# Mixed mLSTM and index-selected attention block over prompt and sample tokens

A Trainium2 kernel in Tile, and a series of changes to it. Each change is traced through the code, then its result is given.

The main loop walks the weight tiles of `ORDER`. ACT and DVE split each tile into a high and a low `F32R` part, the PE multiplies both parts with the split input, and `evac(t - 1, prev)` empties the previous tile's PSUM bank before `product(t, side)` starts. In the middle of each product `side` runs the jobs booked for that slot and advances generators (`index`, `attn`, `attn_sample`, `mlstm`, `mlstm_sample`, `k_natural`) by one `yield`. Most full 128 by 128 transposes are made from 32 by 32 DVE block transposes followed by `carry`, which moves the blocks between partition groups on Pool. `qaT`, `kaT` and many tagged slots serve several phases; Tile orders readers and writers from the order in which the code issues them, so slot numbers decide what each reader sees.

## The inputs

The reference program's inputs, by name, type and shape:

~~~text
x_prompt: float32 [1, 256, 1024]
x_sample: float32 [1, 32, 1024]
cache_k: float32 [1, 256, 8, 128]
cache_v: float32 [1, 256, 8, 128]
cache_idx_k: float32 [1, 256, 64]
state_C: float32 [1, 4, 256, 256]
state_n: float32 [1, 4, 256]
state_m: float32 [1, 4]
w_in: float32 [1024, 11856]
b_gates: float32 [8]
a_norm_g: float32 [1024]
w_out_a: float32 [1024, 1024]
w_out_b: float32 [1024, 1024]
w_o: float32 [1024, 1024]
rel_bias: float32 [32, 8]
ln_g: float32 [1024]
ln_b: float32 [1024]
~~~

## The kernel

This version passes the check below. Parts that the changes do not touch are left out, as marked.

~~~python
from collections import defaultdict
from contextlib import ExitStack
import numpy as np
import concourse.bass as bass
import concourse.tile as tile
from concourse import mybir
from concourse._compat import with_exitstack
F32 = mybir.dt.float32
F32R = mybir.dt.float32r
BF = mybir.dt.bfloat16
AF = mybir.ActivationFunctionType
OP = mybir.AluOpType
AX = mybir.AxisListType
PSUM = bass.MemoryType.PSUM
DRAM = bass.MemoryType.DRAM
D = 1024
TP = 256
TS = 32
T = TP + TS
KT = D // 128
AH, AD = 4, 256
BH, BD = 8, 128
IH, ID = 8, 64
CHUNK = 64
WARM = 18
MID = 4
FIRST = 5
LEAD = T + 128 * FIRST
CALM = 8
PAST = 256
ALPHA = 2.0 ** 0.25
LN_EPS = 1e-5
HEAD_EPS = 1e-6
NREL = 416
REL0 = 287
RUNS = (8, 12, 16, 23, 32, 46, 64, 91)
MASK = -1e30
NOT_ADMISSIBLE = -3.0e38
TAKEN = -3.39e38
TAKEN_LIMIT = -3.2e38
SIZES = [("qa", 1024), ("ka", 1024), ("va", 1024), ("oa", 1024), ("za", 1024), ("ia", 4), ("fa", 4),
         ("qb", 1024), ("kb", 1024), ("vb", 1024), ("zb", 1024), ("qi", 512), ("ki", 64), ("wi", 8),
         ("ga", 1024), ("gb", 1024)]
START = {}
_o = 0
for _n, _s in SIZES:
    START[_n] = _o
    _o += _s
def tile_order():
    order = [("sm", 0)] + [("qi", j) for j in range(4)]
    for h in range(BH):
        order += [("qb", h), ("kb", h)]
        if h == 3:
            order += [("vb", j) for j in range(8)]
    for h in range(AH):
        for n in ("qa", "ka"):
            order += [(n, 2 * h), (n, 2 * h + 1)]
    order += [("va", k) for k in range(KT)]
    order += [("zb", j) for j in range(8)]
    for h in range(AH):
        for j in (2 * h, 2 * h + 1):
            order += [("oa", j), ("za", j)]
    for j in range(8):
        order += [("gb", j), ("wb", j)]
    for j in range(8):
        order += [("ga", j), ("wa", j)]
    order += [("wo", k) for k in range(KT)]
    return order
ORDER = tile_order()
NT = len(ORDER)
POS = {t: i for i, t in enumerate(ORDER)}
def ap_of(t, offset, dims):
    return bass.AP(tensor=t.tensor, offset=t.offset + offset, ap=dims)
@with_exitstack
def body(ctx, tc, a, o):
    nc = tc.nc
    pe, act, dve, pool, sp = nc.tensor, nc.scalar, nc.vector, nc.gpsimd, nc.sync
    P = ctx.enter_context(tc.tile_pool(name="keep", bufs=1))
    ps = ctx.enter_context(tc.tile_pool(name="ps", bufs=1, space=PSUM))
    dr = ctx.enter_context(tc.tile_pool(name="dr", bufs=1, space=DRAM))
    ctx.enter_context(tc.manual_schedule())
    def sb(name, shape, dt=F32, tag=None, bufs=1):
        return P.tile(shape, dt, name=name, tag=tag or name, bufs=bufs)
    def bank(name, n=512):
        return ps.tile([128, 512], F32, name=name, tag="side", bufs=6)
    jobs = defaultdict(list)
    procs = []
    def at(slot, fn, *args):
        jobs[slot].append((fn, args))
    def start(slot, gen):
        at(slot, procs.append, gen)
    quads = tuple(slice(32 * i, 32 * i + 32) for i in range(4))
    def carry(out, turned, rows):
        for i in rows:
            for k in range(4):
                pool.tensor_copy(out(quads[k], quads[i]), turned(quads[i], quads[k]))
    store, lazy, masked = {}, {}, []
    stage = {}
    split = {}
    high = set()
    loaded = set()
    def load_tile(t):
        if t >= NT or t in loaded:
            return
        loaded.add(t)
        stage[t] = sb(f"wst{t}", [128, KT * 128], tag="wst", bufs=8)
        sp.dma_start(stage[t], a["w"][:, t - FIRST])
    def pair(name):
        return (sb(f"wh{name}", [128, KT * 128], F32R, tag="wh", bufs=4),
                sb(f"wl{name}", [128, KT * 128], F32R, tag="wl", bufs=4))
    def split_hi(t):
        if t >= NT or t in high:
            return
        load_tile(t)
        split[t] = pair(t)
        act.copy(split[t][0], stage[t])
        high.add(t)
    def split_lo(t):
        if t >= NT:
            return
        wh, wl = split[t]
        dve.tensor_tensor(wl, stage[t], wh.bitcast(F32), OP.subtract)
# ... lines 123 to 127 left out
    def keep_warm(n):
        for _ in range(n):
            pe.matmul(wp[:, :256], lhsT=warm[:, :128], rhs=warm, start=True, stop=True)
# ... lines 131 to 170 left out
    def bias_table():
        r = rtab
        row = dr.tile([8, 384], F32, name="rrow")
        rows = dr.tile([8, 320], F32, name="rrows")
        scr = dr.tile([128, 8, 384], F32, name="rscr")
        scs = dr.tile([TS, 8, 320], F32, name="rscs")
# ... lines 177 to 217 left out
    def evac_small(p):
        sm = early[:, 1632:1920]
        store["sm"] = sm
        act.copy(sm, p[:, :T])
        at(cur[0] + 1, small_parts)
# ... lines 223 to 237 left out
    def index_weights():
        rows = dr.tile([8, T], F32, name="rwi")
# ... lines 240 to 252 left out
    def gates():
# ... lines 254 to 303 left out
        rows = dr.tile([6, 4, T], F32, name="rgate")
# ... lines 305 to 335 left out
    def evac_qi(j, p):
        act.copy(qis[:, j], p[:, TP:T])
        half = (slice(0, 64), slice(64, 128))
        parts = [(e, slice(t0, t1), slice(c, c + t1 - t0))
                 for e, t0, t1, c in ((0, 64, 128, 128), (0, 128, 256, 0), (1, 64, 256, 192))]
        for e, new, c in parts:
            act.copy(qst[half[e], j, c], p[half[e], new])
        for e, new, c in parts:
            own, other = half[e], half[1 - e]
            dve.tensor_tensor(qst[other, j, c], p[own, new], qst[own, j, c].bitcast(F32), OP.subtract)
    def index():
# ... lines 347 to 349 left out
        for j in range(IH // 2):
# ... lines 351 to 369 left out
            if j == 1:
# ... lines 371 to 377 left out
                for par in range(2):
                    dve.tensor_scalar(srel[par], q[par][:, :T], 0.0, ws[:, par:par + 1], op0=OP.max, op1=OP.mult)
                dve.tensor_tensor(srel[0], srel[0], srel[1], OP.add)
            if j == 2:
                act.copy(accs[0:64], srel[0][64:128])
                pool.tensor_tensor(accs[0:64], accs[0:64], srel[0][0:64], OP.add)
            if j == 3:
                act.copy(srel[1][0:32], accs[32:64])
                pool.tensor_tensor(accs[0:32], accs[0:32], srel[1][0:32], OP.add)
            yield
        for i in range(1, 4):
            act.copy(accs[32 * i:32 * i + 32], accs[0:32])
        odd = sb("odd", [128, 384], tag="lg", bufs=3)
        dve.tensor_copy(odd[64:128, 0:128], acc[0:64, 256:384])
        dve.tensor_tensor(acc[64:128, 256:384], acc[64:128, 256:384], odd[64:128, 0:128], OP.add)
        dve.memset(acc[0:64, 192:256], NOT_ADMISSIBLE)
        top = sb("top", [128, 3, 8])
        for r in range(9):
            if r % 2 or r in (2, 4):
                yield
            for i, (w, rows) in enumerate(((acc[:, 256:384], 128), (acc[:, 0:256], 128), (accs, 128))):
                if r == 8 and i < 2:
                    continue
                tt = top[:rows, i]
                dve.max(tt, w)
                dve.match_replace(w, tt, w, TAKEN)
            yield
        bm = store["bm"]
        dve.memset(acc[0:64, 256:256 + 64], TAKEN)
        dve.memset(acc[0:64, 256 + 64:384], NOT_ADMISSIBLE)
        mk = sb("mk", [128, 384], tag="lg", bufs=3)
        mks = srel[0]
        dve.tensor_scalar(mk, acc, TAKEN_LIMIT, MASK, op0=OP.is_gt, op1=OP.mult)
        dve.tensor_scalar(mks, accs, TAKEN_LIMIT, MASK, op0=OP.is_gt, op1=OP.mult)
        dve.tensor_tensor(bms, bms, mks[:, None, :].to_broadcast([128, 2, T]), OP.add)
        masked.append("sample")
        yield
        for h in range(0, 8, 2):
            dve.tensor_tensor(bm[:, h:h + 2], bm[:, h:h + 2], mk[:, None, :].to_broadcast([128, 2, 384]), OP.add)
            masked.extend((h, h + 1))
            yield
    qbT = sb("qbT", [128, 8, T], tag="a1")
    kbT = sb("kbT", [128, 8, T], tag="a2")
    vn = sb("vn", [128, 2, D], tag="a6")
    vs = sb("vs", [128, 2, 128], tag="v1s")
    xs0 = sb("xs0", [128, KT, TS])
    at(10, lambda: sp.dma_start(xs0, a["first"][:, :, TP:T]))
    cv = sb("cv", [128, 2, D], tag="cv")
    obT = qbT
    def load_cache_k():
        lazy["ckT"] = sb("ckT", [128, 8, PAST], tag="a4")
        sp.dma_start(lazy["ckT"], a["cache_k"])
    at(18, load_cache_k)
    at(22, lambda: sp.dma_start(cv, a["cache_v"]))
    scale = float(np.float32(BD ** -0.5))
    def two_parts(name, src, hi_tag, lo_tag, bufs=1):
        hi, lo = (sb(f"{name}{n}", list(src.shape), F32R, tag=t, bufs=bufs) for n, t in (("h", hi_tag), ("l", lo_tag)))
        act.copy(hi, src)
        dve.tensor_tensor(lo, src, hi.bitcast(F32), OP.subtract)
        return hi, lo
    def three(out, lh, ll, rh, rl, first=True, last=True):
        pe.matmul(out, lhsT=lh, rhs=rh, start=first, stop=False)
        pe.matmul(out, lhsT=lh, rhs=rl, start=False, stop=False)
        pe.matmul(out, lhsT=ll, rhs=rh, start=False, stop=last)
    def sample_logits():
        two = range(2)
        lazy["as"] = q = [bank(f"as{g}") for g in two]
        for c, keys in ((slice(0, 256), lazy["ckT"]), (slice(256, T), kbT[:, :, TP:T])):
            for g in two:
                for i in range(4):
                    h = 4 * g + i
                    pe.matmul(q[g][32 * i:32 * i + 32, c], lhsT=qbT[:, h, TP:T], rhs=keys[:, h], start=True, stop=True)
    def attn_sample():
        while "sample" not in masked:
            yield
        two = range(2)
        q = lazy["as"]
        lgs = [sb(f"lgs{g}", [128, 384], tag="lg", bufs=3)[:, :T] for g in two]
        sts = [sb(f"sts{g}", [128, 4], tag="st", bufs=3) for g in two]
        for g in two:
            dve.scalar_tensor_tensor(lgs[g], q[g][:, :T], scale, bms[:, g], op0=OP.mult, op1=OP.add)
            dve.tensor_reduce(sts[g][:, 0:1], lgs[g], axis=AX.X, op=OP.max, negate=True)
        yield
        for lg, st in zip(lgs, sts):
            act.activation(lg, lg, AF.Exp, bias=st[:, 0:1], accum_out=st[:, 2:3])
        yield
        for g in two:
            lg, st = lgs[g], sts[g]
            dve.reciprocal(st[:, 1:2], st[:, 2:3])
            dve.tensor_scalar(lg, lg, st[:, 1:2], None, op0=OP.mult)
            dve.transpose(bms[:, g], lg)
        pts = [sb(f"pst{g}", [128, 384], tag="kw", bufs=2) for g in two]
        for g in two:
            dve.memset(pts[g][:, 256:384], 0.0)
        for g in two:
            pt = pts[g][:, 0:256].rearrange("p (b k) -> p b k", b=2)
            turned = bms[:, g, 0:256].rearrange("p (b k) -> p b k", b=2)
            carry(lambda p, c: pt[p, :, c], lambda p, c: turned[p, :, c], range(4))
            for i in range(4):
                pool.tensor_copy(pts[g][quads[i], 256 + 32 * i:288 + 32 * i], bms[quads[i], g, 256:T])
        yield
        yield
        yield
        yield
        yield
        q = [bank(f"os{g}") for g in two]
        for g in two:
            for b in range(3):
                for i in range(4):
                    c = slice(128 * (4 * g + i), 128 * (4 * g + i) + 128)
                    pe.matmul(q[g][32 * i:32 * i + 32, 0:128],
                              lhsT=pts[g][:, 128 * b + 32 * i:128 * b + 32 * i + 32],
                              rhs=cv[:, b, c] if b < 2 else vs[:, g], start=(b == 0), stop=(b == 2))
        on = [sb(f"on{g}", [128, 128], tag="ba", bufs=2) for g in two]
        for g in two:
            act.copy(on[g], q[g][:, 0:128])
        yield
        p = bank("ost")
        for g in two:
            pe.transpose(p[:, 128 * g:128 * g + 128], on[g], ident)
        act.copy(obT[:, :, TP:T], p[:, 0:256].rearrange("p (h t) -> p h t", h=8))
    def attn(h):
        while h not in masked:
            yield
        bm = store["bm"]
        qh, ql = two_parts(f"q{h}", qbT[:, h, 128:256], "qph", "qpl")
        kh, kl = two_parts(f"k{h}", kbT[:, h, 0:256], "kph", "kpl")
        yield
        q = bank(f"al{h}")
        pe.matmul(q[:, 256:384], lhsT=qbT[:, h, 0:128], rhs=kbT[:, h, 0:128], start=True, stop=True)
        three(q[:, 0:256], qh, ql, kh, kl)
        lg = sb(f"lg{h}", [128, 384], tag="lg", bufs=3)
        st = sb(f"st{h}", [128, 8], tag="st", bufs=3)
        dve.scalar_tensor_tensor(lg, q[:, :384], scale, bm[:, h], op0=OP.mult, op1=OP.add)
        parts = (slice(0, 256), slice(256, 384))
        for i, s in enumerate(parts):
            dve.tensor_reduce(st[:, i:i + 1], lg[:, s], axis=AX.X, op=OP.max, negate=True)
        yield
        for i, s in enumerate(parts):
            act.activation(lg[:, s], lg[:, s], AF.Exp, bias=st[:, i:i + 1], accum_out=st[:, 4 + i:5 + i])
        yield
        dve.reciprocal(st[:, 2:4], st[:, 4:6])
        turned = bm[:, h].rearrange("p (c k) -> p c k", c=3)
        for i, s, c in ((0, parts[0], slice(128, 384)), (1, parts[1], slice(0, 128))):
            dve.tensor_scalar(lg[:, s], lg[:, s], st[:, 2 + i:3 + i], None, op0=OP.mult)
            dve.transpose(bm[:, h, c], lg[:, s])
        ptf = sb(f"pt{h}", [128, 384], tag="kw", bufs=2)
        pt3 = ptf.rearrange("p (c k) -> p c k", c=3)
        carry(lambda p, c: pt3[p, :, c], lambda p, c: turned[p, :, c], range(4))
        yield
        yield
        yield
        vh, vl = two_parts(f"v{h}", vn[:, 0, 128 * h:128 * h + 128], "vph", "vpl")
        pt = ptf[:, 256:384]
        ph, pl = (sb(f"pt{n}{h}", [128, 256], F32R, tag="hn", bufs=2) for n in "hl")
        act.copy(ph, ptf[:, 0:256])
        dve.tensor_tensor(pl, ptf[:, 0:256], ph.bitcast(F32), OP.subtract)
        yield
        c = slice(128 * h, 128 * h + 128)
        q = bank(f"av{h}")
        three(q[:, 0:256], vh, vl, ph, pl, last=False)
        pe.matmul(q[:, 128:256], lhsT=vn[:, 1, c], rhs=pt, start=False, stop=True)
        act.copy(obT[:, h, 0:TP], q[:, 0:TP])
    qaT = sb("qaT", [128, 8, T], tag="a3")
    kaT = sb("kaT", [128, 8, T])
    def load_states():
        lazy["stC"] = sb("stC", [128, 4, 2, 257])
        sp.dma_start(lazy["stC"], a["state_C"])
    def load_state():
        lazy["v1h"] = sb("v1h", [128, AH, 2, 258], F32R, tag="cv")
        lazy["v1l"] = sb("v1l", [128, AH, 2, 258], F32R, tag="v1l")
        pool.memset(lazy["v1h"][:, :, :, 256:258].bitcast(F32), 1.0)
        pool.memset(lazy["v1l"][:, :, :, 256:258].bitcast(F32), 0.0)
    at(POS["zb", 7], load_state)
    at(POS["qa", 6], load_states)
    def mlstm(h):
# ... lines 554 to 558 left out
        GT = lazy["GT"]
# ... lines 560 to 569 left out
        swl = sb(f"swl{h}", [128, 384], F32R, tag="lg", bufs=3)
        act.copy(swh, sw)
        dve.tensor_tensor(swl, sw, swh.bitcast(F32), OP.subtract)
        v1h, v1l = lazy["v1h"][:, h], lazy["v1l"][:, h]
        v = lazy["va"][:, :, 256 * h:256 * h + 256]
        act.copy(v1h[:, :, 0:256], v)
        dve.tensor_tensor(v1l[:, :, 0:256], v, v1h[:, :, 0:256].bitcast(F32), OP.subtract)
        yield
        yield
        num = [bank(f"n{h}{b}") for b in range(2)]
        for lb, c, sb_ in ((0, 0, 0), (1, 128, 0), (1, 256, 1)):
            first, last = sb_ == 0, sb_ == lb
            c = slice(c, c + 128)
            pe.matmul(num[lb][:, :258], lhsT=swh[:, c], rhs=v1h[:, sb_], start=first, stop=False)
            pe.matmul(num[lb][:, :258], lhsT=swh[:, c], rhs=v1l[:, sb_], start=False, stop=False)
            pe.matmul(num[lb][:, :258], lhsT=swl[:, c], rhs=v1h[:, sb_], start=False, stop=last)
        hn = yield from head_norm(h, num, gnat[:, :, 1, h], tag="hn", bufs=2)
        yield
        turned = qaT[:, d, 0:TP] if h < AH - 1 else sb("ht", [128, 2, 256], tag="kw", bufs=2)
        for b in range(2):
            dve.transpose(turned[:, b], hn[:, b])
        turned = turned.rearrange("p b (v k) -> p v b k", v=2)
        hT = hn.rearrange("p v (b k) -> p v b k", b=2)
        carry(lambda p, c: hT[p, :, :, c], lambda p, c: turned[p, :, :, c], range(4))
        for _ in range(4):
            yield
        while "state_done" not in store or cur[0] <= POS["za", 2 * h + 1] + 1:
            yield
        bah, bal = branch_a()
        ba = []
        for vb in range(2):
            ba.append(sb(f"ba{h}{vb}", [128, TP], tag="ba", bufs=2))
            dve.tensor_tensor(ba[vb], hn[:, vb], GT[:, 2 * h + vb, :TP], OP.mult)
        yield
        for vb in range(2):
            j = 2 * h + vb
            act.copy(bah[:, j, :TP], ba[vb])
            dve.tensor_tensor(bal[:, j, :TP], ba[vb], bah[:, j, :TP].bitcast(F32), OP.subtract)
    def k_natural():
        for h in range(AH):
            k = kaT[:, 2 * h:2 * h + 2, 0:TP]
            turned = sb(f"kn{h}", [128, 2, TP], tag="kw", bufs=2)
            for i in range(2):
                dve.transpose(turned[:, i], k[:, i])
            turned = turned.rearrange("p d (b k) -> p b d k", b=2)
            kn = k.rearrange("p b (d k) -> p b d k", d=2)
            for i in range(4):
                carry(lambda p, c: kn[p, :, :, c], lambda p, c: turned[p, :, :, c], (i,))
                yield
    def k_weighted(h):
        if h == 0:
            lazy["kwh"] = sb("kwh", [128, AH, 2, 256], F32R, tag="a1")
            lazy["kwl"] = sb("kwl", [128, AH, 2, 256], F32R, tag="a3")
        kwh, kwl = lazy["kwh"][:, h], lazy["kwl"][:, h]
        for b in range(2):
            k = kaT[:, 2 * h + b, 0:TP]
            act.activation(kwh[:, b], k, AF.Identity, scale=gnat[:, b, 2, h:h + 1])
            dve.scalar_tensor_tensor(kwl[:, b], k, gnat[:, b, 2, h:h + 1], kwh[:, b].bitcast(F32),
                                     op0=OP.mult, op1=OP.subtract)
    def state_prompt(h):
        kwh, kwl, v1h, v1l = (lazy[n][:, h] for n in ("kwh", "kwl", "v1h", "v1l"))
        if h == 0:
            lazy["oc"] = sb("oc_all", [128, AH, 2, 257], tag="a6")
        oc = lazy["oc"][:, h]
        for kd in range(2):
            p = ps.tile([128, 512], F32, name=f"c{h}{kd}", tag="proj", bufs=2)
            k = slice(128 * kd, 128 * kd + 128)
            for b in range(2):
                pe.matmul(p[:, :258], lhsT=kwh[:, b, k], rhs=v1h[:, b], start=(b == 0), stop=False)
                pe.matmul(p[:, :258], lhsT=kwh[:, b, k], rhs=v1l[:, b], start=False, stop=False)
                pe.matmul(p[:, :258], lhsT=kwl[:, b, k], rhs=v1h[:, b], start=False, stop=(b == 1))
            act.copy(oc[:, kd], p[:, :257])
            if h == AH - 1:
                act.dma_start(o["C_prompt"][:, h, kd:kd + 1], oc[:, kd:kd + 1])
        if h < AH - 1:
            act.dma_start(o["C_prompt"][:, h], oc)
    def branch_a():
        if "bah" not in lazy:
            lazy["bah"] = sb("bah", [128, 8, T], F32R, tag="a1")
            lazy["bal"] = sb("bal", [128, 8, T], F32R, tag="a6")
        return lazy["bah"], lazy["bal"]
    def head_norm(h, num, emn, **kw):
        n = len(num)
        bs = sb(f"bs{h}", [128, n, 6], tag="bs", bufs=2)
        ag = sb(f"ag{h}", [128, n, 2], tag="ag", bufs=2)
        dd = sb(f"dd{h}", [128, n, 2], tag="dd", bufs=2)
        hn = sb(f"hn{h}", [128, n, 256], **kw)
        for b in range(n):
            dve.bn_stats(bs[:, b], num[b][:, 0:256])
            dve.tensor_copy(dd[:, b, 0:1], num[b][:, 256:257])
            dve.bn_aggr(ag[:, b], bs[:, b])
        d0, d1 = dd[:, :, 0], dd[:, :, 1]
        dve.scalar_tensor_tensor(d1, d0, -1.0, d0, op0=OP.mult, op1=OP.max)
        dve.tensor_tensor(d1, d1, emn, OP.max)
        dve.tensor_mul(d0, d1, d1)
        dve.scalar_tensor_tensor(d0, d0, HEAD_EPS, ag[:, :, 1], op0=OP.mult, op1=OP.add)
        pool.tensor_tensor(d1, d0, mhalf[:, :n], OP.pow)
        yield
        dve.scalar_tensor_tensor(d0, ag[:, :, 0], -1.0, d1, op0=OP.mult, op1=OP.mult)
        for b in range(n):
            act.activation(hn[:, b], num[b][:, 0:256], AF.Identity, bias=dd[:, b, 0:1], scale=dd[:, b, 1:2])
        return hn
    def sample_scores():
        lazy["ss"] = s = bank("ss")
        for h in range(AH):
            for kd in range(2):
                pe.matmul(s[32 * h:32 * h + 32, 0:TS], lhsT=kaT[:, 2 * h + kd, TP:T], rhs=qaT[:, 2 * h + kd, TP:T],
                          start=(kd == 0), stop=(kd == 1))
    def mlstm_sample():
        stC = lazy["stC"]
        q3 = qaT[:, :, TP:T]
        s = lazy["ss"]
        sw = sb("sws", [128, 128], tag="sw", bufs=2)
        dve.memset(sw, 0.0)
        for h in range(AH):
            dve.tensor_tensor(sw[quads[h], quads[h]], s[quads[h], 0:TS], wms[quads[h]], OP.mult)
        qs = sb("qs", [128, 8, TS])
        for h in range(AH):
            dve.tensor_tensor(qs[:, 2 * h:2 * h + 2], q3[:, 2 * h:2 * h + 2],
                              qscale[:, h:h + 1, :].to_broadcast([128, 2, TS]), OP.mult)
        yield
        yield
        kn, turned = (sb(f"kn_s{i}", [128, 2, 128], tag="ba", bufs=2) for i in range(2))
        for kd in range(2):
            dve.transpose(turned[:, kd].rearrange("p (h t) -> p h t", h=4), kaT[:, kd:8:2, TP:T])
        carry(lambda p, c: kn[p, :, c], lambda p, c: turned[p, :, c], range(4))
        v1 = sb("v1s", [128, 258], tag="v1s")
        dve.memset(v1[:, 256:258], 1.0)
        act.copy(v1[:, 0:256], lazy["vas"])
        yield
        yield
        yield
        num = bank("ns")
        pe.matmul(num[:, :257], lhsT=sw, rhs=v1[:, :257], start=True, stop=False)
        for kd in range(2):
# ... lines 705 to 731 left out
        GT = lazy["GT"]
# ... lines 733 to 737 left out
        yield
        for vb in range(2):
            act.copy(bah[:, vb:8:2, TP:T], ba[:, vb])
            dve.tensor_tensor(bal[:, vb:8:2, TP:T], ba[:, vb], bah[:, vb:8:2, TP:T].bitcast(F32), OP.subtract)
    mhalf = sb("mhalf", [128, 3])
    at(20, lambda: dve.memset(mhalf, -0.5))
    tmp_sig = {}
    def halves(hi, lo, j, v):
        act.copy(lazy[hi][:, j], v)
        dve.tensor_tensor(lazy[lo][:, j], v, lazy[hi][:, j].bitcast(F32), OP.subtract)
    def natural_copies(dst, p):
        for i in (2, 0, 1, 3):
            act.copy(dst[:, i // 2, 512 * (i % 2):512 * (i % 2) + 512], p[i])
    def evac(t, p):
        n, j = ORDER[t]
        if p is None:
            return
        q = None if n == "va" else p[:, :T]
        if n == "sm":
            evac_small(p)
        elif n == "qi":
            evac_qi(j, p)
        elif n == "qb":
            act.copy(qbT[:, j], q)
        elif n == "kb":
            act.copy(kbT[:, j], q)
            if j == BH - 1:
                at(t + 3, lambda: sp.dma_start(o["k"], kbT))
        elif n == "vb":
            act.copy(kaT[:, j], q)
            dve.transpose(qaT[:, j], kaT[:, j])
            if j % 2:
                two = slice(j - 1, j + 1)
                out = vn.rearrange("p b (h k) -> p h b k", h=8)
                turned = qaT[:, :, 0:TP].rearrange("p h (b k) -> p h b k", b=2)
                at(t + 2, carry, lambda p, c: out[p, two, :, c], lambda p, c: turned[p, two, :, c], range(4))
            if j == KT - 1:
                vsh = qaT[:, :, TP:T].rearrange("p (g i) k -> p i g k", g=2)
                at(t + 2, carry, lambda p, c: vs[p, :, c], lambda p, c: vsh[p, c.start // 32], range(4))
                at(t + 9, lambda: sp.dma_start(o["v"][0:TP].rearrange("(b p) c -> p b c", p=128), vn[:, 0:2]))
                for g in range(2):
                    at(t + 9, lambda g=g: sp.dma_start(
                        ap_of(o["v"], TP * D + 512 * g, [[128, 4], [D, TS], [1, 128]]), vs[:, g]))
        elif n == "qa":
            act.copy(qaT[:, j], q)
        elif n == "ka":
            act.mul(kaT[:, j], q, AD ** -0.5)
        elif n == "va":
            if j == KT - 1:
                va = sb("va", [128, 9 * 256], tag="vaT")
                lazy["va"], lazy["vas"] = va[:, 0:2 * D].rearrange("p (b c) -> p b c", b=2), va[:, 2 * D:]
                natural_copies(lazy["va"], p)
                act.copy(lazy["vas"], p[4][:, 0:256])
        elif n == "zb":
            if j == 0:
# ... lines 793 to 816 left out
        elif n == "wa":
# ... lines 818 to 822 left out
            dve.tensor_tensor(sg, q, sg, OP.mult)
            dve.tensor_tensor(sg, sg, lazy["mB"][:, j], OP.add)
            pool.tensor_copy(lazy["mxs"][:, j], sg[:, TP:T])
            halves("mxh", "mxl", j, sg)
    def moving(n):
        if n == "wb":
            return lazy["bbh"], lazy["bbl"]
        if n == "wa":
            return lazy["bah"], lazy["bal"]
        return xh, xl
    def product(t, side):
        n, j = ORDER[t]
        if n == "wo":
            natural(t, 0)
            side()
            natural(t, 1)
            return None
        if n == "va":
            return values(t, n, j, side)
        h, l = moving(n)
        wh, wl = split.pop(t)
        p = out_bank(t)
        for k in range(KT):
            if k == MID:
                side()
            c = slice(128 * k, 128 * k + 128)
            pe.matmul(p[:, :T], lhsT=wh[:, c], rhs=h[:, k], start=(k == 0), stop=False)
            pe.matmul(p[:, :T], lhsT=wh[:, c], rhs=l[:, k], start=False, stop=False)
            pe.matmul(p[:, :T], lhsT=wl[:, c], rhs=h[:, k], start=False, stop=(k == KT - 1))
        return p
    def values(t, n, k, side):
        if k == 0:
            b = [bank(f"{n}p{i}") for i in range(3)]
            lazy["vp"] = b[:2] + [out_bank(t) for _ in range(2)] + b[2:]
        banks = lazy["vp"]
        wh, wl = split.pop(t)
        for i in range(4):
            if i == 2:
                side()
            r = slice(128 * (i // 2), 128 * (i // 2) + 128)
            c = slice(512 * (i % 2), 512 * (i % 2) + 512)
            pe.matmul(banks[i], lhsT=xh[:, k, r], rhs=wh[:, c], start=(k == 0), stop=False)
            pe.matmul(banks[i], lhsT=xh[:, k, r], rhs=wl[:, c], start=False, stop=False)
            pe.matmul(banks[i], lhsT=xl[:, k, r], rhs=wh[:, c], start=False, stop=(k == KT - 1))
        if k % 4 == 3:
            for kk in range(k - 3, k + 1):
                w = stage[t - k + kk].rearrange("p (i c) -> p i c", i=4)
                for i in range(4):
                    pe.matmul(banks[4][32 * i:32 * i + 32, 0:256], lhsT=xs0[:, kk], rhs=w[:, i],
                              start=(kk == 0), stop=(kk == KT - 1))
        if k < KT - 1:
            return None
        sample_scores()
        return banks
    def natural(t, rows, columns=(0, 1)):
        k = t - POS["wo", 0]
        if k == 0:
            lazy["yp", rows] = [bank(f"yn{rows}{c}") for c in range(2 if rows < 2 else 1)]
        wh, wl = split[t]
        h, l = lazy["mxh"], lazy["mxl"]
        first, last = k == 0, k == KT - 1
        three_ = ((h, wh), (h, wl), (l, wh))
        if rows < 2:
            r = slice(128 * rows, 128 * rows + 128)
            for c in columns:
                p = lazy["yp", rows][c]
                c = slice(512 * c, 512 * c + 512)
                for i, (x, w) in enumerate(three_):
                    pe.matmul(p, lhsT=x[:, k, r], rhs=w[:, c], start=first and i == 0, stop=last and i == 2)
            return
        p, = lazy["yp", rows]
        for q in range(4):
            pe.matmul(p[32 * q:32 * q + 32, 0:256], lhsT=lazy["mxs"][:, k], rhs=stage[t][:, 256 * q:256 * q + 256],
                      start=first, stop=last)
    def out_bank(t):
        if t < FIRST:
            return bank(f"pj{t}")
        return ps.tile([128, 512], F32, name=f"pj{t}", tag="proj", bufs=2)
    def first_products():
        p = [out_bank(t) for t in range(FIRST)]
        for k, (wh, wl) in enumerate(leads):
            for tiles in ((0,), (1, 2, 3, 4)) if k == 0 else (range(FIRST),):
                for w, x in ((wh, xh), (wh, xl), (wl, xh)):
                    for t in tiles:
                        new = slice(CHUNK if ORDER[t][0] == "qi" else 0, T)
                        pe.matmul(p[t][:, new], lhsT=w[:, 128 * t:128 * t + 128], rhs=x[:, k, new],
                                  start=(k == 0 and w is wh and x is xh), stop=(k == KT - 1 and w is wl))
        return p
    def load_tail():
        lazy["xn"] = sb("xn", [128, 2, D], tag="vaT")
        sq = sb("sq", [128, 4, 256], tag="stC")
        lazy["zs"], lazy["gs"], lazy["bs"], lazy["xs"] = (sq[:, i] for i in range(4))
        lazy["bst"] = sb("bst", [128, 2, 2, 6], tag="sg", bufs=3)
        lazy["bss"] = sb("bss", [128, 4, 6])
        sp.dma_start(lazy["xn"], a["x_nat"][0:TP].rearrange("(b p) c -> p b c", p=128))
        sp.dma_start(lazy["xs"], ap_of(a["x_nat"], TP * D, [[256, 4], [D, TS], [1, 256]]))
    def load_affine():
        lazy["z"] = sb("z_", [128, 2, D], tag="xl")
        gb = sb("lngb", [128, 2, D], tag="xh")
        lazy["g"], lazy["b"] = gb[:, 0], gb[:, 1]
        for n, src in (("g", "ln_g"), ("b", "ln_b")):
            sp.dma_start(lazy[n], ap_of(a[src], 0, [[0, 128], [1, D]]))
            for q in range(4):
                sp.dma_start(lazy[n + "s"][32 * q:32 * q + 32], ap_of(a[src], 256 * q, [[0, 32], [1, 256]]))
    at(POS["ga", 3], load_tail)
    at(POS["wo", 0], load_affine)
    def statistics(b, r, records):
        mv = sb(f"mv{b}", [128, 2])
        nr = sb(f"nr{b}", [128, 2])
        dve.bn_aggr(mv[r], records)
        dve.tensor_scalar(mv[r, 1:2], mv[r, 1:2], LN_EPS, None, op0=OP.add)
        pool.tensor_tensor(nr[r, 1:2], mv[r, 1:2], mhalf[r, 0:1], OP.pow)
        return mv, nr
    def finish():
        z, zs, bst, bss = lazy["z"], lazy["zs"], lazy["bst"], lazy["bss"]
        g, be = lazy["g"], lazy["b"]
        def residual(b, c):
            half = slice(512 * c, 512 * c + 512)
            dve.scalar_tensor_tensor(z[:, b, half], lazy["xn"][:, b, half], ALPHA, lazy["yp", b][c],
                                     op0=OP.mult, op1=OP.add)
            dve.bn_stats(bst[:, b, c], z[:, b, half])
        def centred(b):
            mv, nr = statistics(b, slice(0, 128), bst[:, b].rearrange("p a b -> p (a b)"))
            dve.scalar_tensor_tensor(z[:, b], z[:, b], mv[:, 0:1], g, op0=OP.subtract, op1=OP.mult)
            return nr[:, 1:2]
        def scaled(b, rs):
            for c in (slice(0, 512), slice(512, 1024)):
                dve.scalar_tensor_tensor(z[:, b, c], z[:, b, c], rs, be[:, c], op0=OP.mult, op1=OP.add)
        def put(b, c):
            c = slice(512 * c, 512 * c + 512)
            sp.dma_start(o["y"][128 * b:128 * b + 128, c], z[:, b, c])
# ... lines 954 to 975 left out
        residual(1, 0)
        dve.scalar_tensor_tensor(zs, zs, nr[:, 0:1], lazy["gs"], op0=OP.subtract, op1=OP.mult)
        dve.scalar_tensor_tensor(zs, zs, nr[:, 1:2], lazy["bs"], op0=OP.mult, op1=OP.add)
        sp.dma_start(ap_of(o["y"], TP * D, [[256, 4], [D, TS], [1, 256]]), zs)
        residual(1, 1)
        rs = centred(1)
        state_prompt(1)
        scaled(1, rs)
        for c in range(2):
            put(1, c)
        for h in range(2, AH):
            state_prompt(h)
    start(FIRST + 3, index())
    s0 = POS["kb", 7] + 4
    at(s0 - 3, sample_logits)
    start(s0 - 2, attn_sample())
    for h in range(BH):
        start(s0 + 2 + (5 * h) // 2, attn(h))
    for h in range(AH):
        start(POS["za", 2 * h + 1] - 4, mlstm(h))
    start(POS["zb", 0], mlstm_sample())
    start(POS["gb", 6], k_natural())
    for h in range(AH):
        at(POS["wo", 0] + h, k_weighted, h)
    at(POS["wo", 0] + 3, state_prompt, 0)
    cur = [0]
    def side():
        for fn, args in jobs.pop(cur[0], []):
            fn(*args)
        for g in list(procs):
            if next(g, StopIteration) is StopIteration:
                procs.remove(g)
    def free_from(i):
        n, j = ORDER[i - 8]
        return POS[n, j | 3] if n == "va" else 0
    first = first_products()
    for t in (FIRST, FIRST + 1):
        split_hi(t)
        split_lo(t)
    split_hi(FIRST + 2)
    held = {FIRST: (0, 1), FIRST + 1: (2,), FIRST + 2: (3,), FIRST + 3: (4,)}
    for t in range(FIRST, NT - 4):
        cur[0] = t
        for i in range(FIRST, t + 10):
            if free_from(i) <= t:
                load_tile(i)
        if FIRST < t < CALM:
            evac(t - 1, prev)
        for i in held.get(t, ()):
            evac(i, first[i])
        if t < CALM:
            split_hi(t + 3)
        split_lo(t + 2)
        if t >= CALM:
            evac(t - 1, prev)
            split_hi(t + 3)
        prev = product(t, side)
    split_lo(NT - 2)
    split_hi(NT - 1)
    split_lo(NT - 1)
    finish()
    assert not procs and not jobs, (procs, jobs)
def constants():
    cst = np.zeros((128, 160), np.float32)
    i = np.arange(128)
    cst[i, i] = 1.0
    s, l = np.meshgrid(i, i, indexing="ij")
    cst[:, 128:160] = np.tile(np.where(s > l, MASK, 0.0)[:TS, :TS], (4, 1))
    return cst
def pack_weights(x, w_in, w_out_a, w_out_b, w_o):
    first = np.zeros((128, KT, LEAD), np.float32)
    first[:, :, :T] = x.T.reshape(KT, 128, T).transpose(1, 0, 2)
    w = np.zeros((128, NT, KT, 128), np.float32)
    for t, (n, j) in enumerate(ORDER):
        if n == "sm":
            cols = ((0, "ki", 64), (64, "ia", 4), (68, "wi", 8), (96, "fa", 4))
            for at, src, size in cols:
                w[:, t, :, at:at + size] = (w_in[:, START[src]:START[src] + size]
                                            .reshape(KT, 128, size).transpose(1, 0, 2))
            continue
        if n == "wo":
            w[:, t] = w_o[128 * j:128 * j + 128].reshape(128, KT, 128)
            continue
        if n == "va":
            w[:, t] = w_in[128 * j:128 * j + 128, START[n]:START[n] + D].reshape(128, KT, 128)
            continue
        if n in START:
            src, c = w_in, START[n] + 128 * j
        else:
            src, c = {"wa": w_out_a, "wb": w_out_b}[n], 128 * j
        w[:, t] = src[:, c:c + 128].reshape(KT, 128, 128).transpose(1, 0, 2)
    first[:, :, T:] = w[:, :FIRST].transpose(0, 2, 1, 3).reshape(128, KT, 128 * FIRST)
    return first, np.ascontiguousarray(w[:, FIRST:]).reshape(128, NT - FIRST, KT * 128)
def kernel(x_prompt, x_sample, cache_k, cache_v, cache_idx_k, state_C, state_n, state_m,
           w_in, b_gates, a_norm_g, w_out_a, w_out_b, w_o, rel_bias, ln_g, ln_b):
    import concourse.bacc as bacc
    from concourse.bass_utils import run_bass_kernel_spmd
    f = lambda v: np.asarray(v)
    c = np.ascontiguousarray
    x = np.concatenate([f(x_prompt)[0], f(x_sample)[0]], axis=0)
# ... lines 1076 to 1098 left out
    for name, v in ins.items():
        arrays["in_" + name] = v
        a[name] = nc.dram_tensor("in_" + name, v.shape, mybir.dt.from_np(v.dtype), kind="ExternalInput").ap()
    for name, shape in outs.items():
        o[name] = nc.dram_tensor("out_" + name, shape, F32, kind="ExternalOutput").ap()
# ... lines 1104 to 1118 left out
~~~

## The check

Each version is built for the chip and then run in the instruction-level simulator with its race detector on. The run must end, and the outputs must be finite and agree with the reference within bounds. A version can fail by a data race (a PSUM bank conflict among them), a semaphore race, a deadlock, NaN or inf, wrong values, a read of memory that it has not written, or a refusal by the build. The simulator fills memory that was never written with NaN and refuses most reads of bytes that still belong to an earlier tile. Tile gives a tile its slot at its first write; tiles of one tag take their slots in the order in which the code first writes them, while other ready work may be reordered; a deadlock over slots is found when the kernel is built.

## Change 1, to the kernel above

~~~diff
--- before.py
+++ after.py
@@ -770,10 +770,11 @@
                 two = slice(j - 1, j + 1)
                 out = vn.rearrange("p b (h k) -> p h b k", h=8)
                 turned = qaT[:, :, 0:TP].rearrange("p h (b k) -> p h b k", b=2)
-                at(t + 2, carry, lambda p, c: out[p, two, :, c], lambda p, c: turned[p, two, :, c], range(4))
+                carry(lambda p, c: out[p, two, :, c], lambda p, c: turned[p, two, :, c], range(4))
             if j == KT - 1:
-                vsh = qaT[:, :, TP:T].rearrange("p (g i) k -> p i g k", g=2)
-                at(t + 2, carry, lambda p, c: vs[p, :, c], lambda p, c: vsh[p, c.start // 32], range(4))
+                for i in range(4):
+                    for k in range(4):
+                        pool.tensor_copy(vs[quads[i], :, quads[k]], qaT[quads[k], i:8:4, TP:T])
                 at(t + 9, lambda: sp.dma_start(o["v"][0:TP].rearrange("(b p) c -> p b c", p=128), vn[:, 0:2]))
                 for g in range(2):
                     at(t + 9, lambda g=g: sp.dma_start(
@@ -849,6 +850,8 @@
             pe.matmul(p[:, :T], lhsT=wh[:, c], rhs=h[:, k], start=(k == 0), stop=False)
             pe.matmul(p[:, :T], lhsT=wh[:, c], rhs=l[:, k], start=False, stop=False)
             pe.matmul(p[:, :T], lhsT=wl[:, c], rhs=h[:, k], start=False, stop=(k == KT - 1))
+        if (n, j) == ("kb", BH - 1):
+            sample_logits()
         return p
     def values(t, n, k, side):
         if k == 0:
@@ -987,7 +990,6 @@
             state_prompt(h)
     start(FIRST + 3, index())
     s0 = POS["kb", 7] + 4
-    at(s0 - 3, sample_logits)
     start(s0 - 2, attn_sample())
     for h in range(BH):
         start(s0 + 2 + (5 * h) // 2, attn(h))
~~~

The change issues the `vb` carries inside `evac` instead of two slots later, writes the `vs` copies out as a loop, and calls `sample_logits` at the end of the last `kb` tile's `product`. Two things are to be checked: whether the rewritten loop puts each block of `qaT` where `vs` held it before, and whether all of `kbT` is written before `sample_logits` reads it.

`carry` copies `turned(quads[i], quads[k])` into `out(quads[k], quads[i])`, and `vsh[p, k]` is heads k and k + 4 of `qaT[:, :, TP:T]`. The removed call thus filled `vs[quads[k], :, quads[i]]` from `qaT[quads[i], k:8:4, TP:T]`. The loop makes the same sixteen copies with the names `i` and `k` exchanged. `evac` of `vb` 7, tile 20, issues them in iteration 21, behind the `dve.transpose` into `qaT[:, 7]`, so every block lands where it did.

`kb` 7 is tile 28. The loop runs `evac(t - 1, prev)` ahead of `prev = product(t, side)`, so `act.copy(kbT[:, j], q)` for j = 7 is issued in iteration 29. The product of tile 28 now ends with `sample_logits()`, which reads `kbT[:, :, TP:T]` for all eight heads; g = 1, i = 3 reads `kbT[:, 7]`. That matmul is traced before the copy, so Tile can hold the copy behind the read but not the read behind the copy. Head 7's sample keys are read before the instruction that fills them.

Verdict: it reads memory that it has not written, or goes out of bounds.

Result: the version read memory that it had not written, or went out of bounds.

~~~text
RuntimeError: Attempt to read data for sbuf tensor kbT_189 (id: 57) accessed memory that's uninitialized
~~~

## Change 2, to the kernel above

~~~diff
--- before.py
+++ after.py
@@ -50,8 +50,7 @@
     order = [("sm", 0)] + [("qi", j) for j in range(4)]
     for h in range(BH):
         order += [("qb", h), ("kb", h)]
-        if h == 3:
-            order += [("vb", j) for j in range(8)]
+    order += [("vb", k) for k in range(KT)]
     for h in range(AH):
         for n in ("qa", "ka"):
             order += [(n, 2 * h), (n, 2 * h + 1)]
@@ -94,7 +93,7 @@
         for i in rows:
             for k in range(4):
                 pool.tensor_copy(out(quads[k], quads[i]), turned(quads[i], quads[k]))
-    store, lazy, masked = {}, {}, []
+    store, lazy = {}, {}
     stage = {}
     split = {}
     high = set()
@@ -393,7 +392,7 @@
         dve.memset(acc[0:64, 192:256], NOT_ADMISSIBLE)
         top = sb("top", [128, 3, 8])
         for r in range(9):
-            if r % 2 or r in (2, 4):
+            if r % 2:
                 yield
             for i, (w, rows) in enumerate(((acc[:, 256:384], 128), (acc[:, 0:256], 128), (accs, 128))):
                 if r == 8 and i < 2:
@@ -409,13 +408,13 @@
         mks = srel[0]
         dve.tensor_scalar(mk, acc, TAKEN_LIMIT, MASK, op0=OP.is_gt, op1=OP.mult)
         dve.tensor_scalar(mks, accs, TAKEN_LIMIT, MASK, op0=OP.is_gt, op1=OP.mult)
-        dve.tensor_tensor(bms, bms, mks[:, None, :].to_broadcast([128, 2, T]), OP.add)
-        masked.append("sample")
         yield
         for h in range(0, 8, 2):
             dve.tensor_tensor(bm[:, h:h + 2], bm[:, h:h + 2], mk[:, None, :].to_broadcast([128, 2, 384]), OP.add)
-            masked.extend((h, h + 1))
-            yield
+            if h % 4 == 0:
+                yield
+        dve.tensor_tensor(bms, bms, mks[:, None, :].to_broadcast([128, 2, T]), OP.add)
+        store["masked"] = True
     qbT = sb("qbT", [128, 8, T], tag="a1")
     kbT = sb("kbT", [128, 8, T], tag="a2")
     vn = sb("vn", [128, 2, D], tag="a6")
@@ -448,7 +447,7 @@
                     h = 4 * g + i
                     pe.matmul(q[g][32 * i:32 * i + 32, c], lhsT=qbT[:, h, TP:T], rhs=keys[:, h], start=True, stop=True)
     def attn_sample():
-        while "sample" not in masked:
+        while "masked" not in store:
             yield
         two = range(2)
         q = lazy["as"]
@@ -497,7 +496,7 @@
             pe.transpose(p[:, 128 * g:128 * g + 128], on[g], ident)
         act.copy(obT[:, :, TP:T], p[:, 0:256].rearrange("p (h t) -> p h t", h=8))
     def attn(h):
-        while h not in masked:
+        while "masked" not in store:
             yield
         bm = store["bm"]
         qh, ql = two_parts(f"q{h}", qbT[:, h, 128:256], "qph", "qpl")
@@ -679,10 +678,14 @@
         stC = lazy["stC"]
         q3 = qaT[:, :, TP:T]
         s = lazy["ss"]
+        tail = sb("tail", [128, 2, 4, TS], tag="ba", bufs=2)
+        for kd in range(2):
+            pool.tensor_copy(tail[:, kd], kaT[:, kd:8:2, TP:T])
         sw = sb("sws", [128, 128], tag="sw", bufs=2)
         dve.memset(sw, 0.0)
         for h in range(AH):
-            dve.tensor_tensor(sw[quads[h], quads[h]], s[quads[h], 0:TS], wms[quads[h]], OP.mult)
+            r = slice(32 * h, 32 * h + 32)
+            dve.tensor_tensor(sw[r, r], s[r, 0:TS], wms[r], OP.mult)
         qs = sb("qs", [128, 8, TS])
         for h in range(AH):
             dve.tensor_tensor(qs[:, 2 * h:2 * h + 2], q3[:, 2 * h:2 * h + 2],
@@ -770,10 +773,11 @@
                 two = slice(j - 1, j + 1)
                 out = vn.rearrange("p b (h k) -> p h b k", h=8)
                 turned = qaT[:, :, 0:TP].rearrange("p h (b k) -> p h b k", b=2)
-                at(t + 2, carry, lambda p, c: out[p, two, :, c], lambda p, c: turned[p, two, :, c], range(4))
+                carry(lambda p, c: out[p, two, :, c], lambda p, c: turned[p, two, :, c], range(4))
             if j == KT - 1:
-                vsh = qaT[:, :, TP:T].rearrange("p (g i) k -> p i g k", g=2)
-                at(t + 2, carry, lambda p, c: vs[p, :, c], lambda p, c: vsh[p, c.start // 32], range(4))
+                for i in range(4):
+                    for k in range(4):
+                        pool.tensor_copy(vs[quads[i], :, quads[k]], qaT[quads[k], i:8:4, TP:T])
                 at(t + 9, lambda: sp.dma_start(o["v"][0:TP].rearrange("(b p) c -> p b c", p=128), vn[:, 0:2]))
                 for g in range(2):
                     at(t + 9, lambda g=g: sp.dma_start(
@@ -849,6 +853,8 @@
             pe.matmul(p[:, :T], lhsT=wh[:, c], rhs=h[:, k], start=(k == 0), stop=False)
             pe.matmul(p[:, :T], lhsT=wh[:, c], rhs=l[:, k], start=False, stop=False)
             pe.matmul(p[:, :T], lhsT=wl[:, c], rhs=h[:, k], start=False, stop=(k == KT - 1))
+        if (n, j) == ("vb", KT - 1):
+            sample_logits()
         return p
     def values(t, n, k, side):
         if k == 0:
@@ -986,8 +992,7 @@
         for h in range(2, AH):
             state_prompt(h)
     start(FIRST + 3, index())
-    s0 = POS["kb", 7] + 4
-    at(s0 - 3, sample_logits)
+    s0 = POS["vb", 7] + 4
     start(s0 - 2, attn_sample())
     for h in range(BH):
         start(s0 + 2 + (5 * h) // 2, attn(h))
~~~

The change moves the `vb` tiles behind all `qb` and `kb` tiles, issues their carries at once, calls `sample_logits` after the last `vb` product, uses one `masked` flag, and adds `tail`. Two things are to be checked: whether every carry out of `qaT` is issued before the `qa` evacuations overwrite it, and whether `qbT`, `kbT` and `ckT` are complete when `sample_logits` reads them.

The tile list now has `qb` and `kb` at 5 to 20, `vb` at 21 to 28 and `qa` 0 at 29. `evac` handles `vb` j in iteration 22 + j: a copy into `kaT[:, j]`, a transpose into `qaT[:, j]` and, at odd j, sixteen Pool copies of heads j − 1 and j, both already transposed. Iteration 29 adds the sixteen `vs` copies over all heads. The copies `act.copy(qaT[:, j], q)` for `qa` are traced from iteration 30 on, so Tile holds each behind those of these reads that touch its head.

`qb` 7 and `kb` 7, tiles 19 and 20, are evacuated in iterations 20 and 21, and `load_cache_k` runs in slot 18. `sample_logits` follows the last matmul of tile 28, so each operand's writer is traced first.

`store["masked"] = True` follows the four `bm` additions and the `bms` addition, so no attention generator reads an unmasked bias, and every reader of `mk` is traced before an attention generator writes an `lg` tile. `s0` is still 32. `tail` copies `kaT` columns filled by iteration 45, in slot 53.

Verdict: it passes the check.

Result: the version passed the check.

## Change 3, to the kernel above

~~~diff
--- before.py
+++ after.py
@@ -1007,7 +1007,7 @@
                 procs.remove(g)
     def free_from(i):
         n, j = ORDER[i - 8]
-        return POS[n, j | 3] if n == "va" else 0
+        return POS[n, j | 3] if n in ("vb", "va") else 0
     first = first_products()
     for t in (FIRST, FIRST + 1):
         split_hi(t)
@@ -1023,12 +1023,10 @@
             evac(t - 1, prev)
         for i in held.get(t, ()):
             evac(i, first[i])
-        if t < CALM:
-            split_hi(t + 3)
+        split_hi(t + 3)
         split_lo(t + 2)
         if t >= CALM:
             evac(t - 1, prev)
-            split_hi(t + 3)
         prev = product(t, side)
     split_lo(NT - 2)
     split_hi(NT - 1)
@@ -1056,7 +1054,7 @@
         if n == "wo":
             w[:, t] = w_o[128 * j:128 * j + 128].reshape(128, KT, 128)
             continue
-        if n == "va":
+        if n in ("vb", "va"):
             w[:, t] = w_in[128 * j:128 * j + 128, START[n]:START[n] + D].reshape(128, KT, 128)
             continue
         if n in START:
~~~

The change packs the `vb` weights in row blocks as for `va`, extends `free_from` to `vb`, and issues `split_hi(t + 3)` before `split_lo(t + 2)` in every iteration. Two things are to be checked: whether the path `product` takes for `vb` reads the layout `pack_weights` now writes, and whether the `wh` and `wl` slots are free in the new split order.

For `vb` tile j, `pack_weights` now stores `w_in` row 128j + p, `vb` column 128k + c, at partition p of block k. `product` sends only `n == "va"` to `values`, so a `vb` tile runs the general loop, which multiplies block k of `wh` and `wl` with `h[:, k]`, input features 128k onward, and sums over k. That loop needs row 128k + p, column 128j + c. The two agree only for k = j, so seven of the eight blocks of every `vb` tile are the wrong weights. The sums are finite and go through `kaT` and `qaT` into `vn` and `vs`, which feed `o["v"]` and both attention parts.

`wh` has four slots, so `split_hi(t + 3)` takes the slot of tile t − 1, whose product was issued in iteration t − 1. `split_lo(t + 2)` takes the `wl` slot of tile t − 2 and reads a `wh` copied in iteration t − 1. The later `evac(t - 1, prev)` waits on that same product, so no wait closes on itself. The slots are free; the weight layout gives wrong values.

Verdict: it gives wrong values.

Result: the version gave wrong values.

~~~text
output 0 (1, 256, 1024): relative error 1.289e-01 (under 2e-2 is asked for); farthest at (0, 78, 201): -0.9166930913925171 for 3.2586677074432373
output 1 (1, 32, 1024): relative error 6.400e-03 (under 2e-2 is asked for); farthest at (0, 1, 561): 4.593357086181641 for 4.092512607574463
output 2 (1, 256, 8, 128): relative error 5.897e-07 (under 2e-2 is asked for); farthest at (0, 117, 7, 24): -2.309293508529663 for -2.3092880249023438
output 3 (1, 256, 8, 128): relative error 1.320e+00 (under 2e-2 is asked for); farthest at (0, 137, 0, 105): 3.355862617492676 for -3.0335750579833984
output 4 (1, 256, 64): relative error 5.751e-07 (under 2e-2 is asked for); farthest at (0, 46, 0): 2.2736172676086426 for 2.2736124992370605
[cut]
~~~

## Change 4, on top of change 2

~~~diff
--- before.py
+++ after.py
@@ -468,16 +468,19 @@
         pts = [sb(f"pst{g}", [128, 384], tag="kw", bufs=2) for g in two]
         for g in two:
             dve.memset(pts[g][:, 256:384], 0.0)
+        yield
+        yield
+        p = [bank(f"aspt{g}") for g in two]
         for g in two:
-            pt = pts[g][:, 0:256].rearrange("p (b k) -> p b k", b=2)
-            turned = bms[:, g, 0:256].rearrange("p (b k) -> p b k", b=2)
-            carry(lambda p, c: pt[p, :, c], lambda p, c: turned[p, :, c], range(4))
+            for b in two:
+                pe.transpose(p[g][:, 128 * b:128 * b + 128], lgs[g][:, 128 * b:128 * b + 128], ident)
+        for g in two:
+            pe.transpose(p[g][:TS, 256:384], lgs[g][:, 256:T], ident)
+        for g in two:
+            act.copy(pts[g][:, 0:256], p[g][:, 0:256])
             for i in range(4):
-                pool.tensor_copy(pts[g][quads[i], 256 + 32 * i:288 + 32 * i], bms[quads[i], g, 256:T])
-        yield
-        yield
-        yield
-        yield
+                r = slice(32 * i, 32 * i + 32)
+                act.copy(pts[g][r, 256 + 32 * i:288 + 32 * i], p[g][:TS, 256 + 32 * i:288 + 32 * i])
         yield
         q = [bank(f"os{g}") for g in two]
         for g in two:
@@ -516,21 +519,18 @@
             act.activation(lg[:, s], lg[:, s], AF.Exp, bias=st[:, i:i + 1], accum_out=st[:, 4 + i:5 + i])
         yield
         dve.reciprocal(st[:, 2:4], st[:, 4:6])
-        turned = bm[:, h].rearrange("p (c k) -> p c k", c=3)
-        for i, s, c in ((0, parts[0], slice(128, 384)), (1, parts[1], slice(0, 128))):
+        for i, s in enumerate(parts):
             dve.tensor_scalar(lg[:, s], lg[:, s], st[:, 2 + i:3 + i], None, op0=OP.mult)
-            dve.transpose(bm[:, h, c], lg[:, s])
-        ptf = sb(f"pt{h}", [128, 384], tag="kw", bufs=2)
-        pt3 = ptf.rearrange("p (c k) -> p c k", c=3)
-        carry(lambda p, c: pt3[p, :, c], lambda p, c: turned[p, :, c], range(4))
-        yield
-        yield
         yield
         vh, vl = two_parts(f"v{h}", vn[:, 0, 128 * h:128 * h + 128], "vph", "vpl")
-        pt = ptf[:, 256:384]
+        p = bank(f"apt{h}")
+        for i, c in enumerate((256, 0, 128)):
+            pe.transpose(p[:, 128 * i:128 * i + 128], lg[:, c:c + 128], ident)
+        pt = sb(f"pt{h}", [128, 128], tag="sw", bufs=2)
         ph, pl = (sb(f"pt{n}{h}", [128, 256], F32R, tag="hn", bufs=2) for n in "hl")
-        act.copy(ph, ptf[:, 0:256])
-        dve.tensor_tensor(pl, ptf[:, 0:256], ph.bitcast(F32), OP.subtract)
+        act.copy(ph, p[:, 0:256])
+        act.copy(pt, p[:, 256:384])
+        dve.tensor_tensor(pl, p[:, 0:256], ph.bitcast(F32), OP.subtract)
         yield
         c = slice(128 * h, 128 * h + 128)
         q = bank(f"av{h}")
@@ -584,14 +584,6 @@
             pe.matmul(num[lb][:, :258], lhsT=swl[:, c], rhs=v1h[:, sb_], start=False, stop=last)
         hn = yield from head_norm(h, num, gnat[:, :, 1, h], tag="hn", bufs=2)
         yield
-        turned = qaT[:, d, 0:TP] if h < AH - 1 else sb("ht", [128, 2, 256], tag="kw", bufs=2)
-        for b in range(2):
-            dve.transpose(turned[:, b], hn[:, b])
-        turned = turned.rearrange("p b (v k) -> p v b k", v=2)
-        hT = hn.rearrange("p v (b k) -> p v b k", b=2)
-        carry(lambda p, c: hT[p, :, :, c], lambda p, c: turned[p, :, :, c], range(4))
-        for _ in range(4):
-            yield
         while "state_done" not in store or cur[0] <= POS["za", 2 * h + 1] + 1:
             yield
         bah, bal = branch_a()
@@ -678,14 +670,10 @@
         stC = lazy["stC"]
         q3 = qaT[:, :, TP:T]
         s = lazy["ss"]
-        tail = sb("tail", [128, 2, 4, TS], tag="ba", bufs=2)
-        for kd in range(2):
-            pool.tensor_copy(tail[:, kd], kaT[:, kd:8:2, TP:T])
         sw = sb("sws", [128, 128], tag="sw", bufs=2)
         dve.memset(sw, 0.0)
         for h in range(AH):
-            r = slice(32 * h, 32 * h + 32)
-            dve.tensor_tensor(sw[r, r], s[r, 0:TS], wms[r], OP.mult)
+            dve.tensor_tensor(sw[quads[h], quads[h]], s[quads[h], 0:TS], wms[quads[h]], OP.mult)
         qs = sb("qs", [128, 8, TS])
         for h in range(AH):
             dve.tensor_tensor(qs[:, 2 * h:2 * h + 2], q3[:, 2 * h:2 * h + 2],
~~~

The change replaces the carries in `attn_sample` and the block transposes and carries in `attn` with `pe.transpose` through PSUM, removes those on `hn` in `mlstm`, and drops `tail`. Two things are to be checked: whether the diagonal blocks of `pts` receive each head's own keys from `p[g][:TS, 256:384]`, and whether `hn` has the orientation of `GT` when `mlstm` multiplies them.

`lgs[g]` has the 32 sample queries of head 4g + i on partitions 32i onward, and its columns 256 to 287 are the sample keys. The transpose into `p[g][:TS, 256:384]` puts keys on partitions 0 to 31 and head i's queries in columns 256 + 32i onward. Each `act.copy` moves those 32 columns to partitions 32i of the same columns of `pts[g]`, which is where `vs[:, g]` keeps head 4g + i. The diagonal blocks hold each head's own keys.

`num[lb]` is `swh[:, c]` against `v1h[:, sb_]`, so its partitions are the 128 tokens of block lb and its columns the features, and `head_norm` keeps this in `hn[:, b]`. `GT[:, 2 * h + vb, :TP]` has tokens along the row, and `bah` is the moving operand of `wa`, which contracts features on partitions. Between `head_norm` and the multiplication only yields, the wait loop on `state_done` and `cur[0]`, and the call of `branch_a()` remain. `hn[:, vb]` is 128 by 256 in either orientation, so the build accepts it, and token p, feature c is multiplied by the gate of feature p, token c. Every prompt column entering `wa` is wrong.

Verdict: it gives wrong values.

Result: the version gave wrong values.

~~~text
output 0 (1, 256, 1024): relative error 5.421e-01 (under 2e-2 is asked for); farthest at (0, 21, 445): 6.538954257965088 for -7.898266792297363
output 1 (1, 32, 1024): relative error 1.065e-06 (under 2e-2 is asked for); farthest at (0, 28, 46): 8.518880844116211 for 8.51890754699707
output 2 (1, 256, 8, 128): relative error 5.897e-07 (under 2e-2 is asked for); farthest at (0, 117, 7, 24): -2.309293508529663 for -2.3092880249023438
output 3 (1, 256, 8, 128): relative error 5.890e-07 (under 2e-2 is asked for); farthest at (0, 7, 7, 5): -0.9925287365913391 for -0.9925239086151123
output 4 (1, 256, 64): relative error 5.751e-07 (under 2e-2 is asked for); farthest at (0, 46, 0): 2.2736172676086426 for 2.2736124992370605
[cut]
~~~

## Change 5, to the kernel above

~~~diff
--- before.py
+++ after.py
@@ -621,10 +621,15 @@
             lazy["kwh"] = sb("kwh", [128, AH, 2, 256], F32R, tag="a1")
             lazy["kwl"] = sb("kwl", [128, AH, 2, 256], F32R, tag="a3")
         kwh, kwl = lazy["kwh"][:, h], lazy["kwl"][:, h]
+        p = bank(f"kt{h}")
+        for kd in range(2):
+            for b in range(2):
+                pe.transpose(p[:, 256 * b + 128 * kd:256 * b + 128 * kd + 128],
+                             kaT[:, 2 * h + kd, 128 * b:128 * b + 128], ident)
         for b in range(2):
-            k = kaT[:, 2 * h + b, 0:TP]
-            act.activation(kwh[:, b], k, AF.Identity, scale=gnat[:, b, 2, h:h + 1])
-            dve.scalar_tensor_tensor(kwl[:, b], k, gnat[:, b, 2, h:h + 1], kwh[:, b].bitcast(F32),
+            k = slice(256 * b, 256 * b + 256)
+            act.activation(kwh[:, b], p[:, k], AF.Identity, scale=gnat[:, b, 2, h:h + 1])
+            dve.scalar_tensor_tensor(kwl[:, b], p[:, k], gnat[:, b, 2, h:h + 1], kwh[:, b].bitcast(F32),
                                      op0=OP.mult, op1=OP.subtract)
     def state_prompt(h):
         kwh, kwl, v1h, v1l = (lazy[n][:, h] for n in ("kwh", "kwl", "v1h", "v1l"))
@@ -679,10 +684,14 @@
         stC = lazy["stC"]
         q3 = qaT[:, :, TP:T]
         s = lazy["ss"]
+        tail = sb("tail", [128, 2, 4, TS], tag="ba", bufs=2)
+        for kd in range(2):
+            pool.tensor_copy(tail[:, kd], kaT[:, kd:8:2, TP:T])
         sw = sb("sws", [128, 128], tag="sw", bufs=2)
         dve.memset(sw, 0.0)
         for h in range(AH):
-            dve.tensor_tensor(sw[quads[h], quads[h]], s[quads[h], 0:TS], wms[quads[h]], OP.mult)
+            r = slice(32 * h, 32 * h + 32)
+            dve.tensor_tensor(sw[r, r], s[r, 0:TS], wms[r], OP.mult)
         qs = sb("qs", [128, 8, TS])
         for h in range(AH):
             dve.tensor_tensor(qs[:, 2 * h:2 * h + 2], q3[:, 2 * h:2 * h + 2],
@@ -770,10 +779,11 @@
                 two = slice(j - 1, j + 1)
                 out = vn.rearrange("p b (h k) -> p h b k", h=8)
                 turned = qaT[:, :, 0:TP].rearrange("p h (b k) -> p h b k", b=2)
-                at(t + 2, carry, lambda p, c: out[p, two, :, c], lambda p, c: turned[p, two, :, c], range(4))
+                carry(lambda p, c: out[p, two, :, c], lambda p, c: turned[p, two, :, c], range(4))
             if j == KT - 1:
-                vsh = qaT[:, :, TP:T].rearrange("p (g i) k -> p i g k", g=2)
-                at(t + 2, carry, lambda p, c: vs[p, :, c], lambda p, c: vsh[p, c.start // 32], range(4))
+                for i in range(4):
+                    for k in range(4):
+                        pool.tensor_copy(vs[quads[i], :, quads[k]], qaT[quads[k], i:8:4, TP:T])
                 at(t + 9, lambda: sp.dma_start(o["v"][0:TP].rearrange("(b p) c -> p b c", p=128), vn[:, 0:2]))
                 for g in range(2):
                     at(t + 9, lambda g=g: sp.dma_start(
~~~

The change makes `k_weighted` transpose `kaT` on the PE into a `kt` bank and read that, adds a `tail` copy in `mlstm_sample`, and issues the `vb` carries at once. Two things are to be checked: whether `kaT` still has features on its partitions when `k_weighted` transposes it, and whether a `side` slot is free for each `kt` bank beside the `yn` banks.

`k_natural` still starts in slot `POS["gb", 6]` = 89. For each head it block-transposes `kaT[:, 2 * h:2 * h + 2, 0:TP]` into `turned`, and `carry` writes the blocks back through `kn`, a view of `kaT` itself. With four yields per head it fills slots 89 to 104. After that, `kaT[:, 2 * h + b, 0:TP]` has token block b on partitions and 256 features along the row. `k_weighted` runs in slots 109 to 112, and its `pe.transpose` turns this back: columns 256b onward of the bank have feature block b on partitions.

`gnat[:, b, 2, h:h + 1]`, a weight per token, then scales feature rows, and `state_prompt` contracts `kwh[:, b, k]` with `v1h[:, b]`, whose partitions are tokens. The sums pair features with tokens, so `o["C_prompt"]` is wrong for all four heads.

The `yn` banks take four of the six `side` slots, which leaves two. Each `kt` bank is read by two ACT and two DVE instructions issued directly behind its transposes, so it is given back within its own job. The slots suffice; the orientation does not hold.

Verdict: it gives wrong values.

Result: the version gave wrong values.

~~~text
output 0 (1, 256, 1024): relative error 1.122e-06 (under 2e-2 is asked for); farthest at (0, 190, 389): 3.71342134475708 for 3.71345853805542
output 1 (1, 32, 1024): relative error 1.065e-06 (under 2e-2 is asked for); farthest at (0, 28, 46): 8.518880844116211 for 8.51890754699707
output 2 (1, 256, 8, 128): relative error 5.897e-07 (under 2e-2 is asked for); farthest at (0, 117, 7, 24): -2.309293508529663 for -2.3092880249023438
output 3 (1, 256, 8, 128): relative error 5.890e-07 (under 2e-2 is asked for); farthest at (0, 7, 7, 5): -0.9925287365913391 for -0.9925239086151123
output 4 (1, 256, 64): relative error 5.751e-07 (under 2e-2 is asked for); farthest at (0, 46, 0): 2.2736172676086426 for 2.2736124992370605
[cut]
~~~
